# A change to a kernel

A Trainium2 kernel in raw Bass. Each change is traced through the code before it is run; then its result is given, and at the end why.

## The inputs

From the reference program:

~~~python
D_MODEL = 1024
BATCH = 1
SEQ = 256
DEPTH = 1
DEC_BATCH = 8
DEC_SEQ = 1
PAST_LEN = 2048
PAGE_SIZE = 128
N_HEADS = 16
QK_NOPE = 64
QK_ROPE = 32
QK_DIM = QK_NOPE + QK_ROPE
V_HEAD = 64
Q_LORA = 384
KV_LORA = 256
ROPE_THETA = 10000.0
CONV_CH = 1024
CONV_WIDTH = 31
CONV_BUF = CONV_WIDTH - 1
D_FF = 2816
N_BRANCH = 2
N_MOD = 9
Q_BLOCK = 128
EPS = 1e-6
IN_COLS = Q_LORA + KV_LORA + QK_ROPE + 2 * CONV_CH + N_BRANCH * D_MODEL
kernel_name = 'hybrid_mla_conformer_conv_macaron_step'
~~~

The reference program's inputs, by name, type and shape:

~~~text
x_prompt: float32 [1, 256, 1024]
x_sample: float32 [8, 1, 1024]
c_prompt: float32 [1, 1024]
c_sample: float32 [8, 1024]
cache_kv_latent: float32 [160, 128, 256]
cache_k_rope: float32 [160, 128, 32]
state_conv: float32 [8, 30, 1024]
page_table: int32 [8, 16]
w_ada: float32 [1024, 9216]
b_ada: float32 [9216]
g_norm_ffn1: float32 [1024]
w_ffn1_in: float32 [1024, 5632]
w_ffn1_out: float32 [2816, 1024]
g_norm_mix: float32 [1024]
w_in: float32 [1024, 4768]
g_q_lat: float32 [384]
w_uq: float32 [384, 16, 96]
g_q_head: float32 [96]
g_kv_lat: float32 [256]
w_uk: float32 [256, 16, 64]
w_uv: float32 [256, 16, 64]
g_k_head: float32 [96]
w_attn_out: float32 [16, 64, 1024]
w_dw: float32 [31, 1024]
b_dw: float32 [1024]
g_conv_norm: float32 [1024]
b_conv_norm: float32 [1024]
w_conv_out: float32 [1024, 1024]
w_out: float32 [1024, 1024]
g_norm_ffn2: float32 [1024]
w_ffn2_in: float32 [1024, 5632]
w_ffn2_out: float32 [2816, 1024]
~~~

## The kernel

This version passes the check below. Parts that the changes do not touch are left out, as marked.

~~~python
from contextlib import ExitStack
import numpy as np
import concourse.bass as bass
from concourse import mybir
F32 = mybir.dt.float32
F32R = mybir.dt.float32r
I32 = mybir.dt.int32
ALU = mybir.AluOpType
ACT = mybir.ActivationFunctionType
AX_X = mybir.AxisListType.X
ds = bass.ds
P = 128
D = 1024
KT = D // P
SEQ = 256
NB = 8
T = SEQ + NB
# ... lines 18 to 20 left out
NOPE, ROPE, VH = 64, 32, 64
QK = NOPE + ROPE
QL, KL = 384, 256
LAT = QL + KL + ROPE
LT = (QL + KL) // P
FF = 2816
FT = FF // P
CW = 31
# ... lines 29 to 32 left out
NMOD = 9
NS = 1 + NB
# ... lines 35 to 37 left out
SLOT = 1024
# ... lines 39 to 41 left out
GLU_BANKS = ((4, 6), (4, 6), (0, 2), (2, 6))
LAT_BANK = 0
UQ_BANKS = ((2, 3, 4), (5, 6, 7), (0, 1, 2))
V_BANKS = (6, 0)
# ... lines 46 to 55 stand in the diff
SF1, CF1, GF1, SM, CM, GM, SF2, CF2, GF2 = range(NMOD)
V_ADA, V_G1, V_GM, V_G2, V_BDW, V_GCN, V_BCN, V_GQH, V_GKH, V_N = 0, 72, 80, 88, 96, 104, 112, 120, 121, 122
# ... lines 58 to 66 stand in the diff
TAPS_FIRST = (2, 3, 3, 0, 2, 3, 0, 3, 3, 0, 3, 3, 0, 2, 2, 2)
GATE_PAGES = (3, 6, 9, 12)
GATE_BANKS = (2, 6, 4, 6, 4, 6, 4, 6)
OUT_KTS = [(0, 4), (4, 8), (8, 12), (12, 16), (16, 19), (19, 22)]
def constants():
    c = np.zeros((P, C_N), np.float32)
# ... lines 73 to 76 left out
    half = ROPE // 2
    inv = np.float32(10000.0) ** (-np.arange(half, dtype=np.float32) / np.float32(half))
# ... lines 79 to 90 left out
        self.eng, self.sem, self.n, self.i, self.step = eng, sem, 0, None, 0
    def done(self, ins):
        ins.then_inc(self.sem, 1)
        self.n += 1
    def value(self):
        return self.n if self.i is None else self.i * self.step + self.n
    def wait(self):
        self.eng.wait_ge(self.sem, self.value())
# ... lines 99 to 103 left out
def decoder_layer(nc, x, out):
    ctx = ExitStack()
    with ctx:
        def sem(name):
            return ctx.enter_context(nc.semaphore(name))
        base = [1152]
# ... lines 110 to 119 left out
        wH = sb("wH", [P, 4, SLOT], F32R)
        wL = sb("wL", [P, 4, SLOT], F32R)
        uH = sb("uH", [P, KT, T], F32R)
        uL = sb("uL", [P, KT, T], F32R)
        h = sb("h", [P, KT, T])
        u = sb("u", [P, KT, T])
        const = sb("const", [P, C_N])
        ones = sb("ones", [P, P])
        epsc = sb("epsc", [P, 1])
        vecT = sb("vecT", [P, V_N])
        gbc = sb("gbc", [P, B_N])
        mod = sb("mod", [P, NMOD * KT, NS])
        amod = sb("amod", [P, 3, KT, NS])
        wdw = sb("wdw", [P, KT, CW])
        rs = sb("rs", [P, T])
        rinv = sb("rinv", [P, T])
# ... lines 136 to 140 left out
        ident = const[:, C_ID:C_ID + P]
# ... lines 142 to 156 left out
        Z = W + 25088
        zbuf = sb("zbuf", [P, KT, CW - 1 + T], at=Z)
# ... lines 159 to 164 left out
        vrow = sb("vrow", [P, P], at=o); o += 512
        dwrow = sb("dwrow", [CW, D], at=o); o += 4096
        xrow = sb("xrow", [P, 2, D], at=o); o += 8192
        xsrow = sb("xsrow", [NB, D], at=o); o += 4096
        grow = sb("grow", [1, B_N], at=o); o += 3328
# ... lines 170 to 208 left out
        S = sb("S", [P, 2, NPG + 1, H], at=o + 4096)
# ... lines 210 to 244 left out
        warm = sb("warm", [P, 1], at=o)
        junk = u[:, :, :].rearrange("p a b -> p (a b)")
        KEYS = [[(0, 336, 0, 0), (336, 656, 1, H), (656, 1040, 2, H)],
                [(16, 400, 0, 0), (400, 720, 1, 0), (720, 1056, 2, 0)]]
        SQUARES = [[(0, 2, H, 320, 0), (2, 3, H, 384, 640)], [(0, 1, 0, 384, 0), (1, 3, 0, 320, 384)]]
# ... lines 250 to 255 stand in the diff
        vec_ps, gain_ps, x_ps, st_ps = map(sem, ["vec_ps", "gain_ps", "x_ps", "st_ps"])
        vec_sb, gain_sb, x_sb, st_sb = map(sem, ["vec_sb", "gain_sb", "x_sb", "st_sb"])
        wukh_done, wukl_done = sem("wukh_done"), sem("wukl_done")
        mod_turned = sem("mod_turned")
        qah_done = sem("qah_done")
        ada_in = [sem(f"ada_in{k}") for k in range(14)]
        ada_zero, ada_used, mod_done = sem("ada_zero"), sem("ada_used"), sem("mod_done")
# ... lines 263 to 266 left out
        w_hi, w_lo, w_used = sem("w_hi"), sem("w_lo"), sem("w_used")
        g_free = sem("g_free")
        sq_sum = sem("sq_sum")
        sq_done, ssq_ps, root_done, un_done, uh_done, u_ready = map(
            sem, ["sq_done", "ssq_ps", "root_done", "un_done", "uh_done", "u_ready"])
# ... lines 272 to 314 left out
        def wview(w):
            return w.rearrange("(k p) n -> p k n", p=P)
        @block.sync
        def _(sp):
# ... lines 319 to 327 stand in the diff
            def put(dst, src):
                sp.dma_start(dst, src).then_inc(written, 16)
                n_written[0] += 16
            sp.dma_start(const[:, C_ID:C_ID + P], x["const"][:, C_ID:C_ID + P]).then_inc(in_c, 16)
            sp.dma_start(crow[0:1, :], x["c_prompt"]).then_inc(in_c, 16)
            sp.dma_start(crow[1:NS, :], x["c_sample"]).then_inc(in_c, 16)
            sp.dma_start(xrow[:, :, :], x["x_prompt"].rearrange("o (t p) n -> p (o t) n", p=P)).then_inc(in_x, 16)
            sp.dma_start(xsrow[:, :], x["x_sample"].rearrange("b o n -> (b o) n")).then_inc(in_x, 16)
            def late_loads():
                sp.dma_start(table[:, :], x["page_table"].rearrange("b n -> (b n)").rearrange("(a n) -> a n", a=1)
                             ).then_inc(in_gain, 16)
                put(out["conv_state_sample"][:, 0:CW - 2, :], x["state_conv"][:, 1:CW - 1, :])
# ... lines 340 to 361 left out
            def ada_load(i, parts=range(4)):
                j, slot = ADA_ORDER[i], ADA_SLOT[i]
                if i in ADA_SLOT_FREE:
                    sp.wait_ge(ada_used, ADA_SLOT_FREE[i])
                for c in parts:
# ... lines 367 to 386 stand in the diff
                    late_loads()
                    lo_ = 7
                with sp.Fori(lo_, FT // 2) as j:
                    quad(j)
            def ffn_out(q0, w, between=()):
                v = wview(w)
                for n in range(24):
                    k0, k1 = OUT_KTS[n % 6]
                    col = 256 * (n // 6)
                    chunk(q0 + n // 4, n % 4, v[:, k0:k1, col:col + 256], k1 - k0, 256)
                    for i, c, after in between:
                        if after == n:
                            ada_load(i, (c,))
            def pair_stage(q0, v, col0, pairs):
                with sp.Fori(0, pairs // 2) as i:
                    for n in range(4):
                        col = col0 + 512 * i + 256 * (n // 2)
# ... lines 404 to 411 left out
            sp.wait_ge(w_used, 4 * Q_QKV)
            sp.dma_start(wukF[:, :, :], x["w_uk"].rearrange("(k p) h d -> p k (h d)", p=P)).then_inc(in_wuk, 16)
            def glu_quad(j):
                for k in range(4):
                    col = LAT + (1 - k // 2) * D + 256 * j
# ... lines 417 to 419 left out
            def query_chunk(n):
                k = (n + 2) % 4
                q = Q_UQV + (n + 2) // 4
                sp.wait_ge(w_lo, 4 * q + k - 3)
# ... lines 424 to 450 left out
            def gate_quad(i):
                for n in range(4):
                    col = gate_col + 512 * i + 256 * (n // 2)
                    chunk(Q_GATE + i, n, win[:, 4 * (n % 2):4 * (n % 2) + 4, ds(col, 256)], 4, 256)
            sp.wait_ge(w_lo, 4 * Q_GATE)
            ada_load(ADA_FFN)
            sp.wait_ge(w_used, 4 * Q_GATE)
# ... lines 458 to 464 left out
            sp.dma_start(out["conv_state_prompt"][0, :, :], zst[0:CW - 1, :]).then_inc(zst_out, 16)
            sp.dma_start(out["conv_state_sample"][:, CW - 2, :], zst[CW - 1:CW - 1 + NB, :]).then_inc(zst_out, 16)
            sp.wait_ge(in_gain, 80)
            first_pages(0, range(4))
            sp.wait_ge(ada_used, ADA_ATTN)
# ... lines 470 to 479 left out
            def square_stage(q, v, by_half, after):
                for n in range(8):
                    i, m, e = n // 4, n // 2 % 2, n % 2
                    half, m = (m, e) if by_half else (e, m)
                    col = 512 * i + 256 * m
# ... lines 485 to 490 left out
            sp.wait_ge(w_used, 4 * Q_CO)
# ... lines 492 to 494 left out
            for half in range(2):
                c = slice(512 * half, 512 * half + 512)
                for t, (t0, n) in ((0, TILES[0]), (2, TILES[2])) if half else enumerate(TILES):
                    sp.wait_ge(fin_sb, NT * half + min(t, NT - 1 - half) + 1)
# ... lines 499 to 503 left out
            sp.wait_ge(written, n_written[0])
            sp.wait_ge(zst_out, 32)
        @block.gpsimd
        def _(pool):
# ... lines 508 to 520 stand in the diff
            nc.gpsimd.memset(ktokS[:, :, NOPE:QK], 0.0)
            nc.gpsimd.memset(lqTn[:, :, :], 0.0)
            nc.gpsimd.memset(qbd[:, :, :, :], 0.0).then_inc(memz, 1)
            pool.wait_ge(pv_ps, H)
            nc.gpsimd.memset(S[:, :, NPG, :], NEG).then_inc(memz, 1)
            own = Own(pool, own_pool)
            g = nc.gpsimd
            def sample_rows(f_):
                ys, w = u[:, f_, SEQ:T], wdw[:, f_, :]
                own.done(g.tensor_tensor(ztmp[:, :, :], stbuf[:, f_, :, :],
                                         w[:, 0:CW - 1].unsqueeze(1).to_broadcast([P, NB, CW - 1]), ALU.mult))
                own.done(g.tensor_scalar(ys, zbuf[:, f_, CW - 1 + SEQ:CW - 1 + T], w[:, CW - 1:CW],
# ... lines 533 to 539 left out
            def conv_sum(f_):
# ... lines 541 to 543 left out
                else:
                    pool.wait_ge(ysum_done, f_)
                    g.tensor_tensor(ysum[:, :], ysum[:, :], u[:, f_, :], ALU.add).then_inc(ysum_done, 1)
            pool.wait_ge(st_sb, 4)
            sample_rows(0)
            for b in range(NB):
# ... lines 550 to 553 left out
                nc.gpsimd.tensor_tensor(krq[:, :, :], kr, kr, ALU.mult).then_inc(kr_sq, 1)
# ... lines 555 to 563 left out
            for kt in range(1, KT):
                pool.wait_ge(ysq_done, kt + 1)
                g.tensor_tensor(mrg[:, 0, :], mrg[:, 0, :], mrg[:, kt, :], ALU.add).then_inc(ysq_sum, 1)
# ... lines 567 to 569 left out
        def _(act):
            own = Own(act, own_act)
            f = nc.scalar.activation
            def ahead(q, k, width=SLOT):
                act.wait_ge(w_used, 4 * q + k + 1)
                hi(q + 1, k, width)
            def hi(q, k, width):
                act.wait_ge(w_in[k], 16 * q + 16)
                f(wH[:, k, 0:width], raw[:, k, 0:width], ACT.Copy).then_inc(w_hi, 1)
            act.wait_ge(memz, 1)
            for name, at in (("g_q_lat", B_GQL), ("g_kv_lat", B_GKL), ("g_q_head", B_GQH), ("g_k_head", B_GKH)):
                z = x[name].rearrange("(r n) -> r n", r=1)
                act.dma_start(grow[0:1, at:at + z.shape[1]], z).then_inc(in_gain, 16)
            for name, r in (("b_ada", V_ADA), ("g_norm_ffn1", V_G1), ("g_norm_mix", V_GM), ("g_norm_ffn2", V_G2),
                            ("b_dw", V_BDW), ("g_conv_norm", V_GCN), ("b_conv_norm", V_BCN)):
                z = x[name].rearrange("(r n) -> r n", n=P)
# ... lines 586 to 622 stand in the diff
            def gated_group(q, f0):
                def go(j, b):
                    for k in range(4):
                        ahead(q + j, k)
                    for m in range(2):
                        act.wait_ge(prod_done, f0 + 2 * j + m + 1)
                        f(sg[:, m, :], PS[:, b + 2 + m, 0:T], ACT.Silu).then_inc(sg_done, 1)
                    for m in range(2):
                        act.wait_ge(prod_done, f0 + 2 * j + m + 3)
                        f(aH[:, ds(2 * j + m, 1), :].rearrange("p o n -> p (o n)"), a32[:, m, :], ACT.Copy
                          ).then_inc(ah_done, 1)
                return go
            def ffn_in(q0, g0, f0):
                go = gated_group(q0, f0)
# ... lines 637 to 656 left out
            act.wait_ge(w_used, 4 * Q_QKV + 8)
# ... lines 658 to 670 left out
            f(ss6[:, :], ss6[:, :], ACT.Sqrt, bias=epsc[:, :]).then_inc(lat_root, 1)
# ... lines 672 to 676 left out
            def latent_hi():
                filled(act, "lat")
                f(latH[:, 3:5, 0:SEQ], PS[:, LAT_BANK, :].rearrange("p (a n) -> p a n", a=2), ACT.Copy).then_inc(latH_done, 1)
                f(latH[:, 0:2, 0:SEQ], PS[:, LAT_BANK + 1, :].rearrange("p (a n) -> p a n", a=2), ACT.Copy).then_inc(latH_done, 1)
# ... lines 681 to 683 left out
            def key_rows(t):
# ... lines 685 to 690 left out
                f(ktok[t][0:n, :, 0:NOPE], PS[0:n, 2 * t:2 * t + 2, :].rearrange("p a (h d) -> p (a h) d", d=NOPE),
                  ACT.Copy).then_inc(use_act, 1)
            def query_rows(p):
                act.wait_ge(w_used, 4 * Q_UQV + 2 * p + 4)
# ... lines 695 to 702 left out
            def head_root(i, n):
                z = hss[0:n, i, 0:H // 4 if i == NT else H]
                act.wait_ge(tok_root, 2 * i + 1)
                f(z, z, ACT.Sqrt, bias=epsc[0:n, :], scale=1.0 / QK).then_inc(tok_root, 1)
# ... lines 707 to 716 left out
            def by_head(name, dst, t, b, scale=1.0):
                filled(act, name)
                f(dst[:, :, 128 * t:128 * t + 128], PS[0:QK, b:b + 4, :].rearrange("p a (h n) -> p (a h) n", n=128),
                  ACT.Copy, scale=scale).then_inc(use_act, 1)
# ... lines 721 to 727 left out
            f(wukH, wukF[:, :, :], ACT.Copy).then_inc(wukh_done, 1)
# ... lines 729 to 745 left out
            act.wait_ge(w_used, 4 * Q_UQV + 2)
# ... lines 747 to 764 left out
            f(wukT[:, :, :].rearrange("p a b -> p (a b)"), PS[:, 4:8, :].rearrange("p a b -> p (a b)"),
              ACT.Copy).then_inc(use_act, 1)
# ... lines 767 to 818 left out
            def page_hi(pg, n):
# ... lines 820 to 823 left out
                f(kTH[:, n % 2, :], PS[:, 0, 0:KL], ACT.Copy).then_inc(kTH_done, 1)
            def page_sq(pg, n, s, b):
# ... lines 826 to 829 left out
                bank, c = SCORES[s]
# ... lines 831 to 836 left out
            def norm_roots(b, s):
                act.wait_ge(norm_sum, b + 1)
                f(nsum[:, s, :, :], nsum[:, s, :, :], ACT.Sqrt, bias=epsc[:, :], scale=1.0 / QK).then_inc(norm_root, 1)
# ... lines 840 to 866 left out
            def gate_columns(i):
                for k in range(2):
                    ahead(Q_GATE + i // 2, 2 * (i % 2) + k)
                f(sig[:, 2 * i:2 * i + 2, :], PS[:, GATE_BANKS[i]:GATE_BANKS[i] + 2, 0:T], ACT.Sigmoid).then_inc(g_free, 1)
# ... lines 871 to 884 left out
            f(oT[:, :, SEQ:T], PS[:, 1, 0:64].rearrange("p (f b) -> p f b", b=NB), ACT.Copy).then_inc(os_sb, 1)
# ... lines 886 to 888 left out
            for kt in range(KT):
                f(oH[:, kt, :], oT[:, kt, :], ACT.Copy).then_inc(oh_done, 1)
# ... lines 891 to 897 left out
            f(rs[:, :], PS[:, 3, 0:T], ACT.Sqrt, bias=epsc[:, :], scale=1.0 / D).then_inc(ysd_done, 1)
            gate_columns(6)
            gate_columns(7)
            def conv_gated(kt):
                act.wait_ge(yn_done, kt + 1)
                f(u[:, kt, :], u[:, kt, :], ACT.Silu, scale=vecT[:, V_GCN + kt:V_GCN + kt + 1],
                  bias=vecT[:, V_BCN + kt:V_BCN + kt + 1]).then_inc(ysilu_done, 1)
            conv_gated(0)
            for kt in range(KT):
# ... lines 907 to 909 left out
                f(yH[:, kt, :], u[:, kt, :], ACT.Copy).then_inc(yh_done, 1)
                ahead(Q_AO + kt // 4, kt % 4)
            f(warm[:, :], epsc[:, :], ACT.Sqrt)
            with act.Fori(0, 2) as j:
                for m in range(2):
# ... lines 915 to 917 left out
                    f(uH[:, ds(4 * j + 2 * m, 2), :], mrg[:, ds(4 * j + 2 * m, 2), :], ACT.Copy).then_inc(mh_done, 1)
# ... lines 919 to 942 left out
        def _(dve):
            own = Own(dve, own_dve)
            v = nc.vector
            def ahead(q, k, width=SLOT):
                lo(q + 1, k, width)
            def lo(q, k, width):
                dve.wait_ge(w_hi, 4 * q + k + 1)
                v.tensor_tensor(wL[:, k, 0:width], raw[:, k, 0:width], wH[:, k, 0:width].bitcast(F32),
                                ALU.subtract).then_inc(w_lo, 1)
            dve.sem_inc(kTL_done, 2)
# ... lines 953 to 966 stand in the diff
                own.done(v.tensor_scalar(m, m, 0.5, None, ALU.mult))
# ... lines 968 to 993 stand in the diff
            def mod_columns(i):
                dve.wait_ge(ada_used, i + 1)
                v.transpose(modt[:, :], PS[:, ADA_BANK[i], 0:P]).then_inc(mod_turned, 1)
                dve.wait_ge(mod_turned, i + 1)
                t = slice(4 * ADA_ORDER[i], 4 * ADA_ORDER[i] + 4)
                own.done(v.tensor_tensor(mod[:, t, :], modt[:, :].rearrange("p (a b) -> p a b", a=4)[:, :, 0:NS],
                                         vecT[:, t].unsqueeze(2).to_broadcast([P, 4, NS]), ALU.add))
                own.wait()
                dve.sem_inc(mod_done, 1)
# ... lines 1003 to 1024 stand in the diff
                        ahead(q0 + j, k)
                    dve.wait_ge(g_free, g0 + j + 2)
                    for m in range(2):
                        dve.wait_ge(sg_done, f0 + 2 * j + m + 1)
                        dve.wait_ge(ah_done, h0 + 2 * j + m + 1)
                        v.tensor_tensor(a32[:, m, :], sg[:, m, :], PS[:, b + m, 0:T], ALU.mult
                                        ).then_inc(prod_done, 1)
                    for m in range(2):
                        dve.wait_ge(ah_done, h0 + 2 * j + m + 3)
                        t = ds(2 * j + m, 1)
                        i_ = v.tensor_tensor(aL[:, t, :].rearrange("p o n -> p (o n)"), a32[:, m, :],
                                             aH[:, t, :].rearrange("p o n -> p (o n)").bitcast(F32), ALU.subtract)
                    i_.then_inc(g_free, 1)
# ... lines 1038 to 1043 left out
            def residual(m, b, gate, g):
# ... lines 1045 to 1050 left out
                dve.wait_ge(g_free, g + 2)
# ... lines 1052 to 1054 left out
                v.tensor_tensor(hs, hs, tmp8[:, :, :], ALU.add).then_inc(g_free, 1)
            def ffn_out(q0, g0, gate, last):
                for n in range(24):
                    if n % 6 == 5:
                        dve.wait_ge(w_used, 4 * q0 + n + 1)
# ... lines 1060 to 1092 left out
            def rotate(dst, src, t, n, heads):
                half = ROPE // 2
# ... lines 1095 to 1123 left out
            dve.wait_ge(memz, 5)
            own.done(v.tensor_copy(kvn[0:NB, :], lat[0:NB, 2, QL:QL + KL]))
            def gated(j):
                dve.wait_ge(w_used, 4 * Q_GLU[j] + 4)
# ... lines 1128 to 1133 left out
                dve.sem_inc(g_free, 1)
            def head_sum(i, n):
# ... lines 1136 to 1147 left out
                v.tensor_reduce(hss[0:n, i, :], junk[0:n, 0:H * QK].rearrange("p (h d) -> p h d", h=H),
                                AX_X, ALU.add).then_inc(tok_root, 1)
# ... lines 1150 to 1171 left out
            def query_rope(t):
                part = qtokS[:, :, NOPE:QK] if t == 2 else qtok[:, t, :, NOPE:QK]
# ... lines 1174 to 1359 left out
            def subtract(b, s):
# ... lines 1361 to 1424 left out
            dve.wait_ge(memz, 6)
# ... lines 1426 to 1450 left out
            v.tensor_tensor(olat[:, :, :, :], PS[:, 0, 0:256].rearrange("p (k b h) -> p k h b", k=2, b=NB),
                            den[:, :, :].rearrange("p b h -> p h b").unsqueeze(1).to_broadcast([P, 2, H, NB]),
                            ALU.mult).then_inc(os_sb, 1)
# ... lines 1454 to 1456 left out
            for kt in range(KT):
                v.scalar_tensor_tensor(out=u[:, kt, :], in0=PS[:, 2, 0:T], scalar=-1.0 / D, in1=u[:, kt, :],
                                       op0=ALU.mult, op1=ALU.add).then_inc(yc_done, 1)
# ... lines 1460 to 1470 left out
            for kt in range(KT):
                v.tensor_tensor(u[:, kt, :], u[:, kt, :], rinv[:, :], ALU.mult).then_inc(yn_done, 1)
# ... lines 1473 to 1478 left out
            dve.wait_ge(g_free, G_AO + 2)
            for j in range(2):
                for m in range(2):
# ... lines 1482 to 1485 left out
                    dve.wait_ge(w_used, 4 * (Q_AO + j) + 2 * m + 2)
                    b = 4 * ((G_AO + m) % 2)
                    v.tensor_tensor(mrg[:, t, :], sig[:, t, :], PS[:, b:b + 2, 0:T], ALU.mult).then_inc(g_free, 1)
            with dve.Fori(0, 2) as j:
                own.loop(j, 2)
                for m in range(2):
                    for k in range(2):
                        ahead(Q_CO + j, 2 * m + k)
                    dve.wait_ge(w_used, 4 * (Q_CO + j) + 2 * m + 2)
# ... lines 1495 to 1499 left out
                    v.tensor_tensor(mrg[:, t, :], mrg[:, t, :], ctmp[:, :, :], ALU.add).then_inc(mrg_done, 1)
                    dve.wait_ge(mh_done, 2 * j + m + 1)
                    v.tensor_tensor(uL[:, t, :], mrg[:, t, :], uH[:, t, :].bitcast(F32), ALU.subtract
                                    ).then_inc(g_free, 1)
                own.end(2)
            with dve.Fori(0, 2) as j:
                own.loop(j, 2)
                for m in range(2):
# ... lines 1508 to 1510 left out
                    dve.wait_ge(w_used, 4 * (Q_WO + j) + m + 3)
# ... lines 1512 to 1525 left out
        def _(pe):
            mm = nc.tensor.matmul
            tr = nc.tensor.transpose
            def product(dst, a, b, start, stop):
                mm(dst, a[0], b[0], start=start, stop=False)
                mm(dst, a[0], b[1], start=False, stop=False)
                return mm(dst, a[1], b[0], start=False, stop=stop)
            def pair(q, ks, kts, banks, mov, nk, norm=None, tail=None, rows=None):
                for i, (dq, k) in enumerate(ks):
                    pe.wait_ge(w_lo, 4 * (q + dq) + k + 1)
                    if tail is not None and i == len(ks) - 1:
                        pe.wait_ge(g_free, tail)
                    k0, k1 = kts[i]
# ... lines 1539 to 1545 stand in the diff
                    i_.then_inc(w_used, 1)
                    if rows is not None and i == 2:
                        pe.wait_ge(g_free, rows[1])
                        out_rows(0, 4).then_inc(fin_ps, 1)
                        out_rows(4, 6)
            pe.wait_ge(in_c, 48)
            for kt in range(KT):
                i_ = tr(PS[:, 3, NS * kt:NS * kt + NS], crow[:, P * kt:P * kt + P], ident[0:NS, 0:NS])
            i_.then_inc(c_ps, 1)
            pe.wait_ge(in_x, 32)
            for kt in range(KT):
                if kt >= 4:
                    pe.wait_ge(x_sb, kt - 3)
                c = slice(P * kt, P * kt + P)
                bank = (0, 1, 4, 5)[kt % 4]
                for t in range(2):
                    tr(PS[:, bank, 128 * t:128 * t + 128], xrow[:, t, c], ident)
# ... lines 1563 to 1569 stand in the diff
                i_.then_inc(ssq_ps, 1)
            def mod_rows(i):
                slot, use = ADA_SLOT[i], ADA_SLOT[:i].count(ADA_SLOT[i]) + 1
                bank = ADA_BANK[i]
                if bank in ADA_BANK[:i]:
                    pe.wait_ge(mod_turned, max(k for k in range(i) if ADA_BANK[k] == bank) + 1)
                for kt in range(KT):
                    if kt % 4 == 0:
                        pe.wait_ge(ada_in[2 * slot + kt // 4], 32 * use)
                    w = adaw[slot][:, kt, :].rearrange("p (t g c) -> p g t c", t=4, c=QUAD)
                    for g in range(4):
                        i_ = mm(PS[QUAD * g:QUAD * g + NS, bank, 0:P], csil[:, kt, :], w[:, g, :, :],
# ... lines 1582 to 1606 stand in the diff
                def go(j, b, norm=None):
                    pe.wait_ge(g_free, g0 + j + 1)
                    pair(q0 + j, ks[0], kts, b, (uH, uL), KT, norm)
# ... lines 1610 to 1616 stand in the diff
            def out_rows(k0, k1):
                for t, (t0, n) in enumerate(TILES):
                    for kt in range(k0, k1):
                        i_ = tr(PS[0:n, FIN_BANKS[t][kt // 4], 128 * (kt % 4):128 * (kt % 4) + 128],
                                h[:, kt, t0:t0 + n], ident)
                return i_
            def ffn_out(q0, g0, norm=None):
                for i in range(2):
                    for n in range(2):
                        pe.wait_ge(g_free, g0 + 2 * i + n + 1)
                        if norm is not None:
# ... lines 1628 to 1640 left out
            def pairs(q0, g0, mov, lo_, hi_):
                with pe.Fori(lo_, hi_) as j:
                    for m in range(2):
                        pe.wait_ge(g_free, g0 + 2 * j + m + 1)
                        pair(q0 + j, [(0, 2 * m), (0, 2 * m + 1)], [(0, 4), (4, 8)], 4 * ((g0 + m) % 2), mov, KT)
            ffn_in(Q_FFN1_IN, G_FFN1_IN, 0)
            ffn_out(Q_FFN1_OUT, G_FFN1_OUT, 1)
            def strips(dst, a, parts, start, stop):
                for g in range(4):
                    i_ = mm(dst[QUAD * g:QUAD * g + a.shape[1], :], a, parts[g], start=start, stop=stop)
                return i_
            def latent_samples(kt):
                k = kt % 4
                pe.wait_ge(w_in[k], 16 * (Q_QKV + kt // 4) + 16)
# ... lines 1655 to 1661 stand in the diff
                q, k = Q_QKV + kt // 4, kt % 4
                if kt == 4:
# ... lines 1664 to 1670 stand in the diff
                    i_ = product(PS[0:n, 2 * t + 1, 0:LAT - QL], a, (wH[:, k, QL:LAT], wL[:, k, QL:LAT]),
                                 kt == 0, kt == KT - 1)
                i_.then_inc(w_used, 1)
            def glu(j, part):
                za, zb = GLU_BANKS[j]
                pair(Q_GLU[j], [(0, 2 * part), (0, 2 * part + 1)], [(0, 4), (4, 8)], zb if part == 0 else za, (uH, uL), KT)
            def lat_t(dst, t, c0, w):
                n = TILES[t][1]
                return tr(dst, lat[0:n, t, c0:c0 + w], ident[0:n, 0:n])
            pe.wait_ge(mod_turned, ADA_FFN)
# ... lines 1681 to 1698 left out
            pe.wait_ge(g_free, G_GLU + 3)
            glu(1, 1)
            pe.wait_ge(wukl_done, 1)
            for t, (t0, n) in enumerate(TILES):
                if t == 0:
                    read(pe, "lat")
                if t == 2:
                    pe.wait_ge(g_free, G_GLU + 4)
# ... lines 1707 to 1716 left out
            for n_ in range(2):
                pe.wait_ge(w_lo, 4 * Q_UQV + n_ + 1)
# ... lines 1719 to 1726 left out
                i_.then_inc(w_used, 1)
            for n_ in range(6):
# ... lines 1729 to 1739 left out
                pe.wait_ge(w_lo, 4 * q + k + 1)
                for t, (t0, n) in enumerate(TILES[0:2]):
                    bank, c0 = UQ_BANKS[n_ // 2][t], 256 * (n_ % 2)
# ... lines 1743 to 1746 left out
                i_.then_inc(w_used, 1)
# ... lines 1748 to 1777 left out
            pe.wait_ge(g_free, G_GLU + 5)
# ... lines 1779 to 1786 left out
            pe.wait_ge(g_free, G_GLU + 6)
# ... lines 1788 to 1803 left out
            def scores(hd):
# ... lines 1805 to 1808 left out
                mm(PS[:, b, 128:384], qT[:, hd, 128:256], kT[:, hd, :], start=True, stop=True).then_inc(sc_ps, 1)
            def turn_state(i):
                if i == 0:
                    pe.wait_ge(in_st, 32)
                    pe.wait_ge(mod_turned, ADA_ATTN)
# ... lines 1814 to 1828 left out
            def values(hd):
# ... lines 1830 to 1838 left out
                mm(PS[:, b, c], pTs[:, hd % 2, 256:384], vtok[:, 1, vc], start=False, stop=True).then_inc(pv_ps, 1)
            def denominator(b, s):
                pe.wait_ge(lsum_done, b + 1)
                mm(PS[:, 0, 448:448 + H], ones[:, :], lsum[:, s, :], start=True, stop=True).then_inc(den_ps, 1)
            def turn(use, s, n, pg, b, first):
# ... lines 1844 to 1854 left out
                tr(PS[:, 0, 128:256], kv2[:, NPG * s + n, 128:256], ident).then_inc(kT_ps, 1)
# ... lines 1856 to 1937 left out
            pe.wait_ge(g_free, G_GATE + 3)
# ... lines 1939 to 1961 left out
            mm(PS[:, 2, 0:T], ones[:, :], ysum[:, :], start=True, stop=True).then_inc(mean_ps, 1)
            for i in range(3, 6):
                pe.wait_ge(g_free, G_GATE + i + 1)
                gate_pair(i)
            pe.wait_ge(ysq_sum, KT - 1)
            mm(PS[:, 3, 0:T], ones[:, :], mrg[:, 0, :], start=True, stop=True).then_inc(var_ps, 1)
            for i in range(6, 8):
                pe.wait_ge(g_free, G_GATE + i + 1)
                gate_pair(i)
            pe.wait_ge(ol2_done, KT)
# ... lines 1972 to 1986 stand in the diff
                        if j == 0 and half == 0:
                            pe.wait_ge(g_free, G_CO + 4)
                            pe.wait_ge(mrg_done, 3 + m)
                        elif half == 0:
                            pe.wait_ge(g_free, G_WO + 3 + m)
                        elif j == 0:
                            pe.wait_ge(g_free, G_WO + 2)
                        halves(Q_WO + j, half, m, 4 * ((G_WO + m) % 2))
            mod_rows(ADA_ATTN)
            early_squares(2, 2)
            mod_rows(ADA_ATTN + 1)
            ffn_in(Q_FFN2_IN, G_FFN2_IN, 2)
            ffn_out(Q_FFN2_OUT, G_FFN2_OUT)
            pe.wait_ge(g_free, G_END + 2)
# ... lines 2001 to 2021 left out
~~~

## The check

Each version is built for the chip and then run in the instruction-level simulator with its race detector on. The run must end, and the outputs must be finite and agree with the reference within bounds. A version can fail by a data race, a semaphore race, a deadlock, NaN or inf, wrong values, a read of memory that it has not written, or a refusal by the build. The simulator fills memory that was never written with NaN and refuses most reads of bytes that still belong to an earlier tile.

## Change 1, to the kernel above

~~~diff
--- before.py
+++ after.py
@@ -46,10 +46,10 @@
 G_FFN1_IN, G_FFN1_OUT, G_GLU, G_GATE, G_AO, G_CO, G_WO, G_FFN2_IN, G_FFN2_OUT, G_END = (
     0, 11, 15, 19, 27, 31, 35, 39, 50, 54)
 ADA_J, ADA_W = 18, 512
-ADA_ORDER = [2, 3, 0, 1, 4, 5, 8, 9, 6, 7, 10, 11, 12, 13, 14, 15, 16, 17]
-ADA_SLOT = [0, 1, 2, 3, 4, 5, 3, 4, 5, 3, 4, 5, 3, 0, 1, 2, 5, 6]
+ADA_ORDER = [2, 0, 3, 1, 4, 5, 8, 9, 6, 7, 10, 11, 12, 13, 14, 15, 16, 17]
+ADA_SLOT = [3, 4, 5, 6, 3, 4, 5, 3, 4, 5, 3, 4, 5, 0, 1, 2, 5, 6]
 ADA_FRONT, ADA_FFN, ADA_ATTN = 4, 13, 16
-ADA_BANK = [6, 2] * 5 + [6, 7, 6, 7, 6, 7, 3, 7]
+ADA_BANK = [6, 2, 6, 7] + [6, 2] * 3 + [6, 7, 6, 7, 6, 7, 3, 7]
 ADA_BETWEEN = ((6, 7), (8,), (9,))
 ADA_SLOT_FREE = {i: max(k for k in range(i) if ADA_SLOT[k] == ADA_SLOT[i]) + 1
                  for i in range(ADA_J) if ADA_SLOT[i] in ADA_SLOT[:i]}
@@ -58,9 +58,10 @@
 B_GQL, B_GKL, B_GQH, B_GKH, B_N = 0, 384, 640, 736, 832
 C_ID, C_MASK, C_ROPE, C_NEW, C_SEL, C_N = 0, 128, 512, 704, 832, 848
 QUAD = 32
+NORMED = (0, KT + 2, 2 * KT + 3)
 STRIPS = [slice(QUAD * g, QUAD * g + NB) for g in range(4)]
 LATQ = LAT // 4
-SUMMED = (4, 5, 3)
+SUMMED = (7, 5, 3)
 FIN_BANKS = ((2, 3), (6, 7), (0, 1))
 VALUES_PAGE = 10
 TAPS = (0, 1, 1, 0, 2, 2, 1, 2, 2, 2, 7, 3, 2, 3, 1, 2)
@@ -250,6 +251,7 @@
         SCORES = [(0, 0), (2, 320)]
         PS = ctx.enter_context(nc.psum_tensor("PS", [P, 8, 512], F32))
         in_c, c_ps, csil_done = sem("in_c"), sem("c_ps"), sem("csil_done")
+        in_row = sem("in_row")
         in_vec, in_gain, in_wuk, in_x, in_st, in_wuv = map(
             sem, ["in_vec", "in_gain", "in_wuk", "in_x", "in_st", "in_wuv"])
         memz = sem("memz")
@@ -319,9 +321,7 @@
             def chunk(q, k, src, n_k, width, first=False, strips=0):
                 if strips:
                     sp.wait_ge(s_used, strips)
-                if first:
-                    sp.wait_ge(ada_used, 1)
-                else:
+                if not first:
                     sp.wait_ge(w_lo, 4 * q + k - 3)
                 sp.dma_start(raw[:, k, 0:n_k * width].rearrange("p (k n) -> p k n", k=n_k), src
                              ).then_inc(w_in[k], 16)
@@ -367,20 +367,22 @@
                     sp.dma_start(adaw[slot][:, 2 * c:2 * c + 2, :],
                                  ada_v[:, 2 * c:2 * c + 2, ADA_W * j:ADA_W * j + ADA_W]
                                  ).then_inc(ada_in[2 * slot + c // 2], 16)
-            for i in range(ADA_FRONT):
-                ada_load(i)
             def ffn_in(q0, w, first=False):
                 v = wview(w)
-                def quad(j, first=False, between=()):
+                def quad(j, between=()):
                     for k in range(4):
                         col = (k // 2) * FF + 256 * j
-                        chunk(q0 + j, k, v[:, 4 * (k % 2):4 * (k % 2) + 4, ds(col, 256)], 4, 256, first)
+                        chunk(q0 + j, k, v[:, 4 * (k % 2):4 * (k % 2) + 4, ds(col, 256)], 4, 256)
                         for i, c, after in between:
                             if after == k:
                                 ada_load(i, (c,))
                 lo_ = 0
                 if first:
-                    quad(0, True)
+                    for half in range(2):
+                        ada_load(2 * half)
+                        ada_load(2 * half + 1)
+                        for m in range(2):
+                            chunk(q0, 2 * half + m, v[:, 4 * half:4 * half + 4, ds(m * FF, 256)], 4, 256, first=True)
                     for j in range(1, 7):
                         i, c = ADA_FRONT + (j - 1) // 2, 2 * ((j - 1) % 2)
                         quad(j, between=((i, c, 1), (i, c + 1, 3)))
@@ -508,13 +510,14 @@
             nc.gpsimd.memset(vrow[:, :], 0.0).then_inc(memz, 1)
             nc.gpsimd.memset(ones[:, :], 1.0).then_inc(memz, 1)
             nc.gpsimd.memset(epsc[:, :], EPS).then_inc(memz, 1)
-            nc.gpsimd.memset(zbuf[:, :, 0:CW - 1], 0.0).then_inc(memz, 1)
             def early_sum(n):
                 for kt in range(1, SUMMED[n] + 1):
                     pool.wait_ge(sq_done, KT * n + kt + 1)
                     nc.gpsimd.tensor_tensor(u[:, 0, :], u[:, 0, :], u[:, kt, :], ALU.add).then_inc(sq_sum, 1)
                     pool.wait_ge(sq_sum, sum(SUMMED[:n]) + kt)
             early_sum(0)
+            pool.wait_ge(ada_used, ADA_FRONT)
+            nc.gpsimd.memset(zbuf[:, :, 0:CW - 1], 0.0).then_inc(memz, 1)
             early_sum(1)
             pool.wait_ge(ada_used, ADA_FFN)
             nc.gpsimd.memset(kvn[:, :], 0.0)
@@ -586,37 +589,42 @@
                 act.dma_start(vrow[r:r + z.shape[0], :], z).then_inc(in_vec, 16)
             for name, r in (("g_q_head", V_GQH), ("g_k_head", V_GKH)):
                 act.dma_start(vrow[r:r + 1, 0:QK], x[name].rearrange("(r n) -> r n", r=1)).then_inc(in_vec, 16)
-            act.dma_start(dwrow[:, :], x["w_dw"]).then_inc(in_vec, 16)
-            act.dma_start(const[:, P:C_N], x["const"][:, P:C_N]).then_inc(in_vec, 16)
+            act.dma_start(dwrow[:, :], x["w_dw"]).then_inc(in_row, 16)
+            act.dma_start(const[:, P:C_N], x["const"][:, P:C_N]).then_inc(in_row, 16)
             act.wait_ge(c_ps, 1)
             f(csil[:, :, :], PS[:, 3, 0:KT * NS].rearrange("p (a b) -> p a b", b=NS), ACT.Silu).then_inc(csil_done, 1)
             act.wait_ge(memz, 3)
+            f(warm[:, :], epsc[:, :], ACT.Sqrt)
             def squares(n, kts=range(KT)):
                 for kt in kts:
                     f(u[:, kt, :], h[:, kt, :], ACT.Square).then_inc(sq_done, 1)
             def root(n, bank):
                 act.wait_ge(ssq_ps, n + 1)
                 f(rs[:, :], PS[:, bank, 0:T], ACT.Sqrt, bias=epsc[:, :], scale=1.0 / D).then_inc(root_done, 1)
-            def shifted(n):
-                act.wait_ge(un_done, 9 * n + 1)
-                f(uH[:, :, SEQ:T], u[:, :, SEQ:T], ACT.Copy).then_inc(uh_done, 1)
+            def shifted(n, half=None):
+                kts = range(KT) if half is None else range(4 * half, 4 * half + 4)
+                base = NORMED[n] + (half or 0) * 5
+                act.wait_ge(un_done, base + 1)
+                f(uH[:, kts.start:kts.stop, SEQ:T], u[:, kts.start:kts.stop, SEQ:T], ACT.Copy).then_inc(uh_done, 1)
                 shift = (SF1, SM, SF2)[n]
-                for kt in range(KT):
-                    act.wait_ge(un_done, 9 * n + kt + 2)
+                for i, kt in enumerate(kts):
+                    act.wait_ge(un_done, base + i + 2)
                     f(uH[:, kt, 0:SEQ], u[:, kt, 0:SEQ], ACT.Identity,
                       bias=mod[:, KT * shift + kt, 0:1]).then_inc(uh_done, 1)
             for kt in range(KT):
                 act.wait_ge(x_sb, kt + 1)
                 squares(0, (kt,))
+            root(0, 3)
             act.wait_ge(vec_ps, 1)
-            f(vecT[:, :], PS[:, 7, 72:72 + V_N], ACT.Copy)
-            f(wdw[:, :, :].rearrange("p a b -> p (a b)"), PS[:, 7, 200:200 + KT * CW], ACT.Copy).then_inc(vec_sb, 1)
-            root(0, 0)
-            act.wait_ge(ada_used, 2)
+            f(vecT[:, :], PS[:, 7, P:P + V_N], ACT.Copy).then_inc(vec_sb, 1)
             hi(0, 0, SLOT)
-            shifted(0)
-            for k in range(1, 4):
-                hi(0, k, SLOT)
+            hi(0, 1, SLOT)
+            shifted(0, 0)
+            hi(0, 2, SLOT)
+            shifted(0, 1)
+            hi(0, 3, SLOT)
+            act.wait_ge(vec_ps, 2)
+            f(wdw[:, :, :].rearrange("p a b -> p (a b)"), PS[:, 6, 256:256 + KT * CW], ACT.Copy).then_inc(vec_sb, 1)
             def group_squares(n, g0, g):
                 act.wait_ge(g_free, g0 + g + 3)
                 squares(n, (2 * g, 2 * g + 1))
@@ -953,14 +961,15 @@
             dve.sem_inc(knsum_done, 2)
             dve.sem_inc(g_free, 2)
             dve.sem_inc(prod_done, 2)
-            for m in range(2):
-                v.memset(PS[:, ADA_BANK[m], 0:P], 0.0).then_inc(ada_zero, 1)
-            def scales(n):
+            for bank in (6, 2, 7):
+                v.memset(PS[:, bank, 0:P], 0.0).then_inc(ada_zero, 1)
+            def scales(n, half=None):
                 part, g = ((CF1, V_G1), (CM, V_GM), (CF2, V_G2))[n]
+                a, e = (0, KT) if half is None else (4 * half, 4 * half + 4)
                 own.wait()
                 own.done(v.scalar_tensor_tensor(
-                    out=amod[:, n, :, :], in0=mod[:, KT * part:KT * part + KT, :], scalar=1.0,
-                    in1=vecT[:, g:g + KT].unsqueeze(2).to_broadcast([P, KT, NS]), op0=ALU.add, op1=ALU.mult))
+                    out=amod[:, n, a:e, :], in0=mod[:, KT * part + a:KT * part + e, :], scalar=1.0,
+                    in1=vecT[:, g + a:g + e].unsqueeze(2).to_broadcast([P, e - a, NS]), op0=ALU.add, op1=ALU.mult))
             def half_gate(part):
                 own.wait()
                 m = mod[:, KT * part:KT * part + KT, :]
@@ -968,26 +977,29 @@
             def invert(n):
                 dve.wait_ge(root_done, n + 1)
                 own.done(v.reciprocal(rinv[:, :], rs[:, :]))
-            def prenorm(n):
+            def prenorm(n, half=None):
                 shift = KT * (SF1, SM, SF2)[n]
-                own.wait()
-                us = u[:, :, SEQ:T]
-                own.done(v.tensor_tensor(us, h[:, :, SEQ:T], rinv[:, SEQ:T].unsqueeze(1).to_broadcast([P, KT, NB]),
-                                         ALU.mult))
-                own.wait()
-                own.done(v.tensor_tensor(us, us, amod[:, n, :, 1:NS], ALU.mult))
-                own.wait()
-                v.tensor_tensor(us, us, mod[:, shift:shift + KT, 1:NS], ALU.add).then_inc(un_done, 1)
+                a, e = (0, KT) if half is None else (4 * half, 4 * half + 4)
+                base = NORMED[n] + (half or 0) * 5
+                own.wait()
+                us = u[:, a:e, SEQ:T]
+                own.done(v.tensor_tensor(us, h[:, a:e, SEQ:T],
+                                         rinv[:, SEQ:T].unsqueeze(1).to_broadcast([P, e - a, NB]), ALU.mult))
+                own.wait()
+                own.done(v.tensor_tensor(us, us, amod[:, n, a:e, 1:NS], ALU.mult))
+                own.wait()
+                v.tensor_tensor(us, us, mod[:, shift + a:shift + e, 1:NS], ALU.add).then_inc(un_done, 1)
                 def scaled(kt):
                     v.scalar_tensor_tensor(out=u[:, kt, 0:SEQ], in0=h[:, kt, 0:SEQ], scalar=amod[:, n, kt, 0:1],
                                            in1=rinv[:, 0:SEQ], op0=ALU.mult, op1=ALU.mult).then_inc(un_done, 1)
-                scaled(0)
-                dve.wait_ge(uh_done, 9 * n + 1)
-                v.tensor_tensor(uL[:, :, SEQ:T], us, uH[:, :, SEQ:T].bitcast(F32), ALU.subtract).then_inc(u_ready, 1)
-                for kt in range(KT):
-                    if kt + 1 < KT:
+                scaled(a)
+                dve.wait_ge(uh_done, base + 1)
+                v.tensor_tensor(uL[:, a:e, SEQ:T], us, uH[:, a:e, SEQ:T].bitcast(F32), ALU.subtract
+                                ).then_inc(u_ready, 1)
+                for kt in range(a, e):
+                    if kt + 1 < e:
                         scaled(kt + 1)
-                    dve.wait_ge(uh_done, 9 * n + kt + 2)
+                    dve.wait_ge(uh_done, base + kt - a + 2)
                     v.scalar_tensor_tensor(out=uL[:, kt, 0:SEQ], in0=u[:, kt, 0:SEQ],
                                            scalar=mod[:, shift + kt, 0:1], in1=uH[:, kt, 0:SEQ].bitcast(F32),
                                            op0=ALU.add, op1=ALU.subtract).then_inc(u_ready, 1)
@@ -1003,22 +1015,19 @@
             for kt in range(KT):
                 dve.wait_ge(x_ps, kt + 1)
                 v.tensor_copy(h[:, kt, :], PS[:, (0, 1, 4, 5)[kt % 4], 0:T]).then_inc(x_sb, 1)
+            invert(0)
+            dve.wait_ge(vec_sb, 1)
+            for half in range(2):
+                mod_columns(2 * half)
+                scales(0, half)
+                lo(0, 2 * half, SLOT)
+                mod_columns(2 * half + 1)
+                prenorm(0, half)
+                lo(0, 2 * half + 1, SLOT)
             dve.wait_ge(gain_ps, 1)
             for n, w in ((0, 512), (1, B_N - 512)):
                 i_ = v.tensor_copy(gbc[:, 512 * n:512 * n + w], PS[:, 4 + n, 0:w])
             i_.then_inc(gain_sb, 1)
-            invert(0)
-            dve.wait_ge(vec_sb, 1)
-            mod_columns(0)
-            mod_columns(1)
-            scales(0)
-            mod_columns(2)
-            dve.wait_ge(ada_used, 3)
-            lo(0, 0, SLOT)
-            mod_columns(3)
-            prenorm(0)
-            for k in range(1, 4):
-                lo(0, k, SLOT)
             def ffn_in(q0, g0, f0, h0):
                 def go(j, b):
                     for k in range(4):
@@ -1539,7 +1548,7 @@
                     for m in range(2):
                         for kt in range(k0, k1):
                             if norm is not None and m == 0:
-                                pe.wait_ge(u_ready, (KT + 1) * norm + kt + 2)
+                                pe.wait_ge(u_ready, NORMED[norm] + kt + 2)
                             c = slice((kt - k0) * 256 + 128 * m, (kt - k0) * 256 + 128 * m + 128)
                             i_ = product(PS[:, banks + m, 0:mov[0].shape[2]], (wH[:, k, c], wL[:, k, c]),
                                          (mov[0][:, kt, :], mov[1][:, kt, :]), kt == 0, kt == nk - 1)
@@ -1563,7 +1572,7 @@
                 tr(PS[:, bank, SEQ:T], xsrow[:, c], ident[0:NB, 0:NB]).then_inc(x_ps, 1)
             def early_squares(n, bank):
                 pe.wait_ge(sq_sum, sum(SUMMED[:n + 1]))
-                mm(PS[:, bank, 0:T], ones[:, :], u[:, 0, :], start=True, stop=False)
+                i_ = mm(PS[:, bank, 0:T], ones[:, :], u[:, 0, :], start=True, stop=SUMMED[n] == KT - 1)
                 for kt in range(SUMMED[n] + 1, KT):
                     pe.wait_ge(sq_done, KT * n + kt + 1)
                     i_ = mm(PS[:, bank, 0:T], ones[:, :], u[:, kt, :], start=False, stop=(kt == KT - 1))
@@ -1582,25 +1591,26 @@
                                 start=(kt == 0), stop=(kt == KT - 1))
                 i_.then_inc(ada_used, 1)
             pe.wait_ge(csil_done, 1)
-            pe.wait_ge(ada_zero, 2)
+            pe.wait_ge(ada_zero, 3)
+            pe.wait_ge(x_sb, KT)
+            early_squares(0, 3)
             mod_rows(0)
-            pe.wait_ge(x_sb, KT)
-            early_squares(0, 0)
-            pe.wait_ge(in_gain, 64)
-            mm(PS[:, 4, :], ones[0:1, :], grow[0:1, 0:512], start=True, stop=True)
-            mm(PS[:, 5, 0:B_N - 512], ones[0:1, :], grow[0:1, 512:B_N], start=True, stop=True).then_inc(gain_ps, 1)
-            pe.wait_ge(in_vec, 16 * 11)
-            tr(PS[:, 7, 72:72 + V_N], vrow[0:V_N, :], ident[0:V_N, 0:V_N])
-            for kt in range(KT):
-                i_ = tr(PS[:, 7, 200 + CW * kt:200 + CW * kt + CW], dwrow[:, P * kt:P * kt + P], ident[0:CW, 0:CW])
-            i_.then_inc(vec_ps, 1)
+            pe.wait_ge(in_vec, 16 * 9)
+            tr(PS[:, 7, P:P + V_N], vrow[0:V_N, :], ident[0:V_N, 0:V_N]).then_inc(vec_ps, 1)
             mod_rows(1)
-            mod_rows(2)
-            mod_rows(3)
-            pe.wait_ge(vec_sb, 1)
             pe.wait_ge(root_done, 1)
-            pe.wait_ge(gain_sb, 1)
-            pe.wait_ge(mod_turned, ADA_FRONT)
+            pe.wait_ge(mod_turned, 2)
+            def halves(q, half, m, b, base=None):
+                k = 2 * half + m
+                pe.wait_ge(w_lo, 4 * q + k + 1)
+                for n in range(2):
+                    for kt in range(4 * half, 4 * half + 4):
+                        if base is not None and n == 0:
+                            pe.wait_ge(u_ready, base + kt + 2)
+                        c = slice((kt - 4 * half) * 256 + 128 * n, (kt - 4 * half) * 256 + 128 * n + 128)
+                        i_ = product(PS[:, b + n, 0:T], (wH[:, k, c], wL[:, k, c]), (uH[:, kt, :], uL[:, kt, :]),
+                                     kt == 0, kt == KT - 1)
+                i_.then_inc(w_used, 1)
             def ffn_in(q0, g0, norm):
                 ks = [(0, k) for k in range(2)], [(0, k) for k in range(2, 4)]
                 kts = [(0, 4), (4, 8)]
@@ -1610,7 +1620,30 @@
                     if norm == 2:
                         pe.wait_ge(mod_turned, ADA_J)
                     pair(q0 + j, ks[1], kts, b + 2, (uH, uL), KT)
-                go(0, 4 * (g0 % 2), norm)
+                if norm == 0:
+                    pe.wait_ge(g_free, g0 + 1)
+                    for half in range(2):
+                        for m in range(2):
+                            halves(q0, half, m, 2 * m, half)
+                            if half == m == 0:
+                                mod_rows(2)
+                                pe.wait_ge(vec_sb, 1)
+                                mod_rows(3)
+                        if half == 0:
+                            pe.wait_ge(in_row, 32)
+                            pe.wait_ge(mod_turned, 3)
+                            for kt in range(KT):
+                                i_ = tr(PS[:, 6, 256 + CW * kt:256 + CW * kt + CW], dwrow[:, P * kt:P * kt + P],
+                                        ident[0:CW, 0:CW])
+                            i_.then_inc(vec_ps, 1)
+                            pe.wait_ge(in_gain, 64)
+                            mm(PS[:, 4, :], ones[0:1, :], grow[0:1, 0:512], start=True, stop=True)
+                            mm(PS[:, 5, 0:B_N - 512], ones[0:1, :], grow[0:1, 512:B_N], start=True, stop=True).then_inc(gain_ps, 1)
+                    pe.wait_ge(gain_sb, 1)
+                    pe.wait_ge(vec_sb, 2)
+                    pe.wait_ge(mod_turned, ADA_FRONT)
+                else:
+                    go(0, 4 * (g0 % 2), norm)
                 with pe.Fori(0, 5) as i:
                     for n in range(2):
                         go(2 * i + 1 + n, 4 * ((g0 + 1 + n) % 2))
@@ -1655,7 +1688,7 @@
                 strips(PS[:, 4, 0:LATQ], u[:, kt, SEQ:T],
                        [raw[:, k, LATQ * g:LATQ * g + LATQ] for g in range(4)], kt == 0, kt == KT - 1
                        ).then_inc(s_used, 1)
-            pe.wait_ge(un_done, KT + 2)
+            pe.wait_ge(un_done, NORMED[1] + 1)
             for kt in range(4):
                 latent_samples(kt)
             for kt in range(KT):
@@ -1664,7 +1697,7 @@
                     for n in range(4, KT):
                         latent_samples(n)
                 pe.wait_ge(w_lo, 4 * q + k + 1)
-                pe.wait_ge(u_ready, KT + 1 + kt + 2)
+                pe.wait_ge(u_ready, NORMED[1] + kt + 2)
                 for t, (t0, n) in enumerate(TILES[0:2]):
                     a = (uH[:, kt, t0:t0 + n], uL[:, kt, t0:t0 + n])
                     product(PS[0:n, 2 * t, 0:QL], a, (wH[:, k, 0:QL], wL[:, k, 0:QL]), kt == 0, kt == KT - 1)
@@ -1972,15 +2005,6 @@
             pairs(Q_AO, G_AO, (oH, oL), 0, 2)
             pe.wait_ge(yl_done, KT)
             pairs(Q_CO, G_CO, (yH, yL), 0, 2)
-            def halves(q, half, m, b):
-                k = 2 * half + m
-                pe.wait_ge(w_lo, 4 * q + k + 1)
-                for n in range(2):
-                    for kt in range(4 * half, 4 * half + 4):
-                        c = slice((kt - 4 * half) * 256 + 128 * n, (kt - 4 * half) * 256 + 128 * n + 128)
-                        i_ = product(PS[:, b + n, 0:T], (wH[:, k, c], wL[:, k, c]), (uH[:, kt, :], uL[:, kt, :]),
-                                     kt == 0, kt == KT - 1)
-                i_.then_inc(w_used, 1)
             for j in range(2):
                 for half in range(2):
                     for m in range(2):
~~~

### Trace

1. Hunks in order, with no judgement.
- `ADA_ORDER`, `ADA_SLOT`, `ADA_BANK`: the first jobs become 2,0,3,1 in slots 3,4,5,6 and banks 6,2,6,7; `ADA_SLOT_FREE` follows.
- `NORMED` = (0,10,19); `SUMMED` = (7,5,3).
- New semaphore `in_row`.
- SP: first chunks no longer wait on `ada_used`; loads and chunks are interleaved by half.
- Pool: the `zbuf` pad memset moves after `early_sum(0)` and `ada_used` 4.
- ACT: `in_vec`/`in_row` split, an added write to `warm`, `shifted` by halves, `root(0, 3)`, `vecT` from bank 7 at 128, `wdw` from bank 6 at 256.
- DVE: a third bank memset; `scales` and `prenorm` by halves; `gbc` copied last.
- PE: `early_squares(0, 3)` first, a new group 0 using `halves`, with `mod_rows(2)`, `mod_rows(3)`, transposes and gains placed inside.
- `un_done` and `u_ready` constants for norm 1; `halves` moved up.

2. Does the job order give each half its rows? `mod_columns(i)` writes tiles 4*ADA_ORDER[i] to +4. Job 2 gives tiles 8..11 (CF1, kt 0..3), job 0 gives 0..3 (SF1), job 3 gives 12..15, job 1 gives 4..7. `scales(0, 0)` follows job 2 and reads 8..11. `prenorm(0, 0)` follows job 0. `scales(0, 1)` reads 12..15 after job 3, and the last prenorm follows job 1. `own.wait()` stands before each dependent read, so the data is complete.

3. Counts of the split norm. Half 0 gives `un_done` 1 (samples) and 2..5; half 1 has base 5, giving 6 and 7..10. `uh_done` and `u_ready` count the same. PE waits `base + kt + 2`: half 0 kt 0 → 2, kt 3 → 5; half 1 kt 4 → 1+4+2 = 7, kt 7 → 10. Norm 1 begins at 10 and adds 9, so norm 2 begins at 19 = 2*KT+3. `latent_samples` waits 11, the sample write of norm 1. All agree.

4. Slots. The old waits (raw on `ada_used` 1, `wH` on 2, `wL` on 3) indicate slots 0, 1, 2 lay over raw, wH, wL. The first jobs no longer use these, so removing the three waits is consistent. `ADA_SLOT_FREE`: i=4 → 1, i=5 → 2, i=6 → 3, i=7 → 5, i=12 → 10, i=16 → 13, i=17 → 4. i=13..15 have no entry, but are their slots' first uses; `sp.wait_ge(w_lo, 4 * Q_GATE)` precedes `ada_load(ADA_FFN)`, and the `w_used` wait follows it. PE's `32 * use` gives 32 for i=0..3, 64 for i=4, 32 for i=13 and 64 for i=17. `ada_in` has 14 entries, so index 13 is legal.

5. Do slots 4, 5 and 6, now loaded at the start, lie over `xrow`, `vrow`, `dwrow`, `crow` or `grow`? The slot addresses are left out. What is printed: the pad memset of `zbuf` now waits `ada_used` 4, the last read of slot 6, as an overlay there would need. `aH` is first written after group 0's products, which follow PE's `mod_rows(3)`. Nothing printed shows a conflict. The address of `warm` is left out too; its early write remains unverified.

6. `SUMMED[0]` = 7. Pool sums kt 1..7 with `sq_sum` 1..7. PE waits 7 and issues one matmul with `stop` true; `range(8, 8)` is empty, but `i_` is now assigned by the first `mm`, so `i_.then_inc(ssq_ps, 1)` is bound. For n=1, `range(6, 8)` still stops at kt 7. DVE overwrites `u` only after `root_done` 1, which follows `ssq_ps`, which follows the pool's sums. Closed.

7. Banks in the front.
- Bank 3 held the c transposes; PE waits `csil_done` before the squares, and `root_done` 1 before group 0 writes bank 3.
- Bank 2 held `mod_rows(1)`; `mod_turned` 2 precedes group 0.
- Bank 6: `mod_rows(2)` waits `mod_turned` 1; the `dwrow` transposes wait `mod_turned` 3, and occupy 256..503, inside 512.
- Bank 7: zeros in 0:128 (`ada_zero` 3), vec transpose in 128..249, and `vec_sb` 1 before `mod_rows(3)`.
- Banks 4 and 5: x copies are complete by `x_sb` 8; gains are read before `gain_sb`, which PE awaits before group 1.
- ACT reads bank 6 after `vec_ps` 2, when DVE has finished with it; PE waits `vec_sb` 2 and `mod_turned` 4 before using banks 6 and 7 again.
The Trainium skill's PSUM page makes any two engines in one bank and quadrant an error; none of these overlap.

8. Accumulation. The PSUM page says a first matmul clears the written bits of the whole bank on the quadrants it writes. Group 0 uses bank 0,1 for k=0 and k=2, and 2,3 for k=1 and k=3. Chunk k = 2*half+m holds kts 4*half.. and column m*FF, so banks 0,1 receive the first section and 2,3 the gate section that Silu reads at `b + 2 + m`. Matmuls placed between the halves go to banks 4..7 only. The partial sums survive.

9. Deadlock check. SP's first eight issues carry no waits; quad 1 chunk 0 waits `w_lo` 1. PE: squares, rows 0, vec, rows 1, `root_done`, `mod_turned` 2. DVE reaches rows 1 after `lo(0, 0)`, which needs `w_hi` 1; ACT gives `w_hi` 1 after `vec_ps` 1, which PE gives before rows 1. Then half 0 runs: ACT `hi` 0, 1 and `shifted(0, 0)` match `prenorm(0, 0)` and `lo(0, 1)`. PE's first `halves` needs `w_lo` 1 and `u_ready` 5, neither needing rows 2. DVE's `mod_columns(2)` needs rows 2, issued next. PE's wait for `mod_turned` 3 needs only `lo(0, 1)` and rows 2. DVE `lo(0, 2)` has `w_hi` 3 from ACT after `shifted(0, 0)`; `lo(0, 3)` follows `shifted(0, 1)`. PE's `gain_sb` wait comes after its last `halves`; ACT's `vec_ps` 2 was posted between halves. Pool waits `ada_used` 4, which needs nothing later from Pool. No cycle.

10. Semaphore counts. `in_vec`: 7+2 = 9 transfers, 144. `in_row`: 2, 32. `in_gain` 64 is also raised by the table load, but SP issues that only after quad 6 (`w_lo` 24), which requires `w_used` far above the 2 given before PE's wait; it cannot fill 64 early. `const[:, P:]` reaches DVE through `gain_ps`, posted after the `in_row` wait. `memz` order stays vrow, ones, epsc, zbuf, so `memz` 3 still covers `epsc`, and `memz` 4 is still the zbuf pad. The gain matmuls read `ones`, already ordered by `sq_sum`.

11. Later readers. `wdw` is now covered by `vec_sb` 2; Pool and DVE use it after PE-driven events behind that wait. `halves` in the `Q_WO` stage has `base=None`, so it issues no `u_ready` wait and behaves as before. `g_free` was raised by 2 at the start, so `g0 + 1` passes; `w_used` still gets four increments in k order.

12. Weighing: no printed line yields a fault. The riskiest new access is the early fill of slots 4..6 beside row buffers, with slot 6 against the `zbuf` pad closed by `pool.wait_ge(ada_used, ADA_FRONT)`; the remaining risk is the unseen addresses of those slots and of `warm`, where a failure would be a data race. The forecast is a pass.

Verdict before the run: it passes the check (chance of passing: 77 in 100).

### Result

The version passed the check.

## Why change 1 passed

A near version failed with a data race:

~~~text
PsumBankConflict: PSUM bank conflict (core 0): PE WRITE(PS) and the earlier DVE READ(PS) both use PSUM bank 7, partitions 0-31, and nothing orders them: the earlier instruction is DVE instruction #36 and engine PE is only synchronized with DVE instructions through #31.
Prior Instruction I-4343 : DVE StreamTranspose wait:S[ada_used]>=4 out=[dt.float32@modt_72_set:[[128, 128], [1, 128]]] in=[dt.float32@PS_set+3584:[[4096, 128], [1, 128]]]  update:S[mod_turned]++1
[cut]
~~~

From that version to this one:

~~~diff
--- before.py
+++ after.py
@@ -625,5 +625,5 @@
             hi(0, 3, SLOT)
             act.wait_ge(vec_ps, 2)
-            f(wdw[:, :, :].rearrange("p a b -> p (a b)"), PS[:, 7, 256:256 + KT * CW], ACT.Copy).then_inc(vec_sb, 1)
+            f(wdw[:, :, :].rearrange("p a b -> p (a b)"), PS[:, 6, 256:256 + KT * CW], ACT.Copy).then_inc(vec_sb, 1)
             def group_squares(n, g0, g):
                 act.wait_ge(g_free, g0 + g + 3)
@@ -1632,6 +1632,7 @@
                         if half == 0:
                             pe.wait_ge(in_row, 32)
+                            pe.wait_ge(mod_turned, 3)
                             for kt in range(KT):
-                                i_ = tr(PS[:, 7, 256 + CW * kt:256 + CW * kt + CW], dwrow[:, P * kt:P * kt + P],
+                                i_ = tr(PS[:, 6, 256 + CW * kt:256 + CW * kt + CW], dwrow[:, P * kt:P * kt + P],
                                         ident[0:CW, 0:CW])
                             i_.then_inc(vec_ps, 1)
~~~

The easiest place to break is where PE slips the `dwrow` transposes between the two halves of group 0. By then it has issued `mod_rows(3)` into bank 7, and DVE may still be reading that bank.

The near version sent the transposes to bank 7. The message names the earlier access: a DVE StreamTranspose with `wait:S[ada_used]>=4`, offset 3584 = 7 × 512. That is `mod_columns(3)`. It does not name the PE write; likely it is `tr(PS[:, 7, 256 + CW * kt:...` from the lines that differ. PE had waited for nothing that follows that read, and disjoint columns do not help. The rule comes from the message and from the Trainium skill's PSUM page: two engines in one bank and quadrant must be ordered.

This version uses bank 6 and puts `pe.wait_ge(mod_turned, 3)` first. `mod_rows(0)` and `mod_rows(2)` use bank 6, and the third increment comes from `mod_columns(2)`, DVE's last read of that bank in the front. The still open `mod_columns(3)` reads bank 7. ACT copies `wdw` from bank 6 only after `vec_ps` 2, and PE waits for `vec_sb` 2 and `mod_turned` 4 before group 1. The transposes fill columns 256 to 503, inside the bank. No run on a chip is shown.

The trace in hindsight. The forecast was right. Step 7 decided it: it pairs the bank 6 transposes with `mod_turned` 3, keeps bank 7 for `mod_rows(3)` and follows ACT's read.

Step 5 is false in "`ada_used` 4, the last read of slot 6". `ADA_SLOT[17]` is also 6, as step 4 itself uses, so value 4 ends only the first use and job 17 reads the slot again at `ada_used` 18.

Step 5 rested on left-out addresses of slots 4 to 6, the row buffers and `warm`. The pass settles for the simulator that no race or wrong value follows from them; it does not give the addresses.

To carry over. When transposes or matmuls are slipped into an existing PE sequence, list for their PSUM bank every read or write by another engine that may still be open, and check that PE is ordered after each of them, for instance by a wait on a semaphore raised by each engine's last one or by something that follows it, even when the columns are disjoint.
